# A change to a kernel

A Trainium2 kernel in raw Bass. Each change is traced through the code before it is run; then its result is given, and at the end why.

## The inputs

From the reference program:

~~~python
D_MODEL = 1024
BATCH = 1
SEQ = 1024
DEPTH = 2
DEC_BATCH = 8
DEC_SEQ = 1
PAST_LEN = 2048
PAGE_SIZE = 128
N_MEM = 256
MEM_HEADS = 4
MEM_HD = D_MODEL // MEM_HEADS
FOX_HEADS = 8
FOX_HD = 64
FOX_WIDTH = FOX_HEADS * FOX_HD
Q_BLOCK = 128
POOL_WINDOWS = (2, 4, 8, 16)
POOL_GROUPS = len(POOL_WINDOWS)
POOL_WIDTH = D_MODEL // 2
POOL_GC = POOL_WIDTH // POOL_GROUPS
POOL_BUF = max(POOL_WINDOWS) - 1
SSM_HEADS = 16
SSM_HD = 64
SSM_INNER = SSM_HEADS * SSM_HD
SSM_GROUPS = 2
SSM_STATE = 128
CONV_W = 4
SSM_CHUNK = 128
CONV_CH = SSM_INNER + 2 * SSM_GROUPS * SSM_STATE
GMLP_WIDTH = D_MODEL // 2
GMLP_GROUPS = 4
GMLP_GC = GMLP_WIDTH // GMLP_GROUPS
GMLP_CHUNK = 128
D_FF = -(-8 * D_MODEL // (3 * 256)) * 256
ALPHA = (2 * DEPTH) ** 0.25
BETA = (8 * DEPTH) ** -0.25
LN_EPS = 1e-5
N_AB = (DEPTH + 1) // 2
N_CD = DEPTH // 2
AB_IN = 3 * FOX_WIDTH + FOX_HEADS + POOL_WIDTH
AB_OUT = FOX_WIDTH + POOL_WIDTH
CD_IN = SSM_INNER + CONV_CH + SSM_HEADS + 2 * GMLP_WIDTH
~~~

The reference program's inputs, by name, type and shape:

~~~text
x_prompt: float32 [1, 1024, 1024]
x_sample: float32 [8, 1, 1024]
cache_fox_k: float32 [1, 160, 128, 8, 64]
cache_fox_v: float32 [1, 160, 128, 8, 64]
cache_fox_logf: float32 [1, 160, 128, 8]
state_pool: float32 [1, 8, 15, 512]
state_conv: float32 [1, 8, 3, 1536]
state_ssm: float32 [1, 8, 16, 64, 128]
cache_mem_k: float32 [2, 8, 256, 4, 256]
cache_mem_v: float32 [2, 8, 256, 4, 256]
page_table: int32 [8, 16]
mem_prompt: float32 [1, 256, 1024]
w_in_ab: float32 [1, 1024, 2056]
b_forget: float32 [1, 8]
w_pool: float32 [1, 4, 128, 128]
pool_scale: float32 [1, 512]
w_out_ab: float32 [1, 1024, 1024]
w_in_cd: float32 [1, 1024, 3600]
conv_w: float32 [1, 4, 1536]
conv_b: float32 [1, 1536]
dt_bias: float32 [1, 16]
a_log: float32 [1, 16]
d_skip: float32 [1, 16]
ssm_norm_w: float32 [1, 1024]
gmlp_ln_g: float32 [1, 512]
gmlp_ln_b: float32 [1, 512]
w_spatial: float32 [1, 4, 128, 128]
b_spatial: float32 [1, 4, 128]
w_out_cd: float32 [1, 1536, 1024]
ln_mix_g: float32 [2, 1024]
ln_mix_b: float32 [2, 1024]
w_xq: float32 [2, 1024, 1024]
w_xk: float32 [2, 1024, 1024]
w_xv: float32 [2, 1024, 1024]
w_xo: float32 [2, 1024, 1024]
ln_x_g: float32 [2, 1024]
ln_x_b: float32 [2, 1024]
w_gate: float32 [2, 1024, 2816]
w_up: float32 [2, 1024, 2816]
w_down: float32 [2, 2816, 1024]
ln_ff_g: float32 [2, 1024]
ln_ff_b: float32 [2, 1024]
~~~

## The kernel

This version passes the check below. Parts that the changes do not touch are left out, as marked.

~~~python
from contextlib import ExitStack
import concourse.bass as bass
from concourse import mybir
F32 = mybir.dt.float32
F32R = mybir.dt.float32r
I32 = mybir.dt.int32
ALU = mybir.AluOpType
ACT = mybir.ActivationFunctionType
AX = mybir.AxisListType
RMAX = bass.bass_isa.ReduceOp.max
RADD = bass.bass_isa.ReduceOp.add
ds = bass.ds
P = 128
D = 1024
DC = D // P
SEQ = 1024
NT = SEQ // P
DECB = 8
# ... lines 19 to 24 left out
BIG = 1e30
FH, FD = 8, 64
FW = FH * FD
PAGE, NPG = 128, 16
NPHYS = 160
WINDOWS = (2, 4, 8, 16)
PBUF = 15
# ... lines 32 to 40 left out
def hybrid_step(nc, A, O):
    with ExitStack() as ctx:
        sems = {}
        def sem(name):
            if name not in sems:
                sems[name] = ctx.enter_context(nc.semaphore(name))
            return sems[name]
        def sb(name, shape, dt=F32, at=None):
            return (at or ctx).enter_context(nc.sbuf_tensor(name, shape, dt))
# ... lines 50 to 54 left out
        ident = sb("ident", [P, P])
# ... lines 56 to 63 left out
        nmax = sb("nmax", [P, 8])
        rsum = sb("rsum", [P, 8])
        rinv = sb("rinv", [P, 8])
        st_sum = sb("st_sum", [P, 4, DECB])
        page_idx = sb("page_idx", [1, DECB * NPG], I32)
        lf_new = sb("lf_new", [P, DECB * FH])
        sc_new = sb("sc_new", [1, DECB * FH])
        s_red = sb("s_red", [P, 4, DECB * FH])
# ... lines 72 to 74 left out
        s_new = sb("s_new", [P, 4, DECB])
        inv_cnt = sb("inv_cnt", [P, 4, 16])
        w_small = sb("w_small", [P, DC, SH])
        xs_area = ExitStack()
        xs = sb("xs", [P, 2, DC, TOK], F32R, xs_area)
        rest = ExitStack()
# ... lines 81 to 87 stand in the diff
        prow = sb("prow", [P, 2, P], F32, rest)
        rest.close()
        rest = ExitStack()
        sum_x = sb("sum_x", [P, TOK], F32, rest)
        sum_sq = sb("sum_sq", [P, TOK], F32, rest)
        sq = sb("sq", [P, TOK], F32, rest)
        ln_rest = ExitStack()
        hs = sb("hs", [P, 2, DC, TOK], F32R, ln_rest)
        ln_rest.close()
        ln_rest = ExitStack()
        qx = sb("qx", [P, DC, TOK], F32, ln_rest)
        mem_s = sb("mem_s", [P, 2, DC, NMEM], F32R, ln_rest)
        mkT = sb("mkT", [P, DC, NMEM], F32, ln_rest)
        mem_n = sb("mem_n", [P, 2, D], F32, ln_rest)
        ln_rest.close()
        rest.close()
        xs_area.close()
# ... lines 105 to 119 stand in the diff
        sc_area.close()
        xs_area.close()
        xs_area = ExitStack()
        rows = sb("rows", [FH, 5, TOK], F32, xs_area)
        lf_nat = sb("lf_nat", [P, NT + 1, FH], F32, xs_area)
        xs_area.close()
        xs_area = ExitStack()
        mkv = sb("mkv", [P, 4, 2, D], F32, xs_area)
        qbx = sb("qbx", [P, 2, D], F32, xs_area)
        probx = sb("probx", [P, 2, D], F32, xs_area)
        pTx = sb("pTx", [P, 2, 2 * MH, P], F32, xs_area)
        qn = sb("qn", [DECB, D], F32, xs_area)
        xs_area.close()
        rest = ExitStack()
        sb("beside_xs", [P, 2, DC, TOK], F32R, rest)
        xbc = sb("xbc", [P, 12, TOK], F32, rest)
        acc = sb("acc", [P, 2, TOK], F32, rest)
        work = sb("work", [P, 4, 1024], F32, rest)
        tail = sb("tail", [P, 12, CONVW - 1 + DECB], F32, rest)
        convT = sb("convT", [P, 12, DECB, CONVW - 1], F32, rest)
        dtn = sb("dtn", [P, 2, NT, SH], F32, rest)
        ends = sb("ends", [P, SH, NT], F32, rest)
        sdt = sb("sdt", [P, 2, DC, DECB], F32, rest)
        dec_end = sb("dec_end", [P, NT, SH], F32, rest)
        dec_chunk = sb("dec_chunk", [P, SH, NT], F32, rest)
        ys = sb("ys", [P, DC, DECB], F32, rest)
        rest.close()
        rest = ExitStack()
        sb("beside_xs_too", [P, 2, DC, TOK], F32R, rest)
        sb("under_yd", [P, DC, TOK], F32, rest)
        yd_s = sb("yd_s", [P, 2, 4, TOK], F32R, rest)
        rest.close()
        b_nat = work[:, 0:2].rearrange("p a (i n) -> p (a i) n", n=2 * SN)
        cbT = work[:, 2:4].rearrange("p g (i n) -> p g i n", n=P)
        xs_area = ExitStack()
        xdt = sb("xdt", [P, NT, SI], F32, xs_area)
        hprev = sb("hprev", [P, NT, SI], F32, xs_area)
        xs_area.close()
        xs_area = ExitStack()
        rows16 = sb("rows16", [SH, 6, TOK], F32, xs_area)
        ctail = sb("ctail", [CONVW - 1 + DECB, CCH], F32, xs_area)
        xs_area.close()
        xs_area = ExitStack()
        gv = sb("gv", [P, 4, TOK], F32, xs_area)
        gu = sb("gu", [P, 4, TOK], F32, xs_area)
        sst = sb("sst", [P, DECB, DC, SN], F32, xs_area)
        xs_area.close()
        ps = ctx.enter_context(nc.psum_tensor("ps", [P, 8, 512], F32))
        ps_set = [ps[:, 0:3, 0:TB], ps[:, 3:6, 0:TB]]
        lf_flat = lf_pg[:].rearrange("p b g h -> p (b g h)")
# ... lines 170 to 192 left out
        def loop(eng, n, body):
            if n == 1:
                body(0)
            else:
                with eng.Fori(0, n) as i:
                    body(i)
        def load_pair(sp, g, src0, src1, nk=DC, first=False):
# ... lines 200 to 238 left out
        COL = {"ln_mix_g": 0, "ln_mix_b": 16, "ln_x_g": 32, "ln_x_b": 48, "ln_ff_g": 64,
# ... lines 240 to 243 left out
        q_d = scratch("q_d", [DECB, FW])
        ks_d = scratch("ks_d", [DECB, FH])
        c_d = scratch("c_d", [FH, SEQ])
# ... lines 247 to 256 left out
        def sp_setup(sp):
            for n, name in enumerate(("ln_mix_g", "ln_mix_b", "ln_x_g", "ln_x_b", "ln_ff_g", "ln_ff_b",
                                      "pool_scale", "conv_b", "ssm_norm_w", "gmlp_ln_g", "gmlp_ln_b")):
                src = A[name].rearrange("a (c p) -> (a c) p", p=P)
                sp.dma_start(prow[COL[name]:COL[name] + src.shape[0], 0, :], src).then_inc(sem("rows_in"), 16)
            sp.dma_start(prow[0:48, 1, :], A["conv_w"].rearrange("a j (c p) -> (a j c) p", p=P)).then_inc(sem("rows_in"), 16)
            for n, (t0, m) in enumerate(tiles):
                if n >= 2:
                    sp.wait_ge(sem("xT_ready"), n - 1)
# ... lines 266 to 271 stand in the diff
            sp.dma_start(tiny[0:SH, 2:3], A["a_log"].rearrange("a h -> h a")).then_inc(sem("w_small_in"), 16)
        def pool_setup(pool):
            then = chain(pool, "pool_setup")
            then(pool.memset(ident[:], 0.0))
            then(pool.memset(future[:], 0.0))
            then(pool.memset(ones[:], 1.0))
# ... lines 278 to 286 left out
            pool.affine_select(out=ident[:], in_=ident[:], compare_op=ALU.not_equal, fill=1.0, base=0,
                               pattern=[[-1, P]], channel_multiplier=1).then_inc(sem("const_ready"), 1)
            pool.affine_select(out=future[:], in_=future[:], compare_op=ALU.is_ge, fill=BIG, base=0,
# ... lines 290 to 299 left out
        def pe_setup(pe):
            pe.wait_ge(sem("const_ready"), N_CONST)
            pe.wait_ge(sem("rows_in"), 16 * 12)
            pe.transpose(ps[:, 0, 0:P], prow[:, 0, :], ident[:])
            pe.transpose(ps[:, 0, P:P + 48], prow[0:48, 1, :], ident[0:48, 0:48]).then_inc(pe_steps, mark("colsT_ready"))
            for n, (t0, m) in enumerate(tiles):
# ... lines 306 to 308 left out
                for c in range(DC):
                    mm = pe.transpose(ps[:, 2 + 2 * (n % 2) + c // 4, m * (c % 4):m * (c % 4 + 1)],
                                      xin[0:m, n % 2, P * c:P * (c + 1)], ident[0:m, 0:m])
# ... lines 312 to 333 left out
        def sp_stream(sp, name, src, nk=DC, skip=0):
            g0, n = G0[name], G1[name] - G0[name]
            if skip < n:
                loop(sp, n - skip, lambda i: load_pair(sp, g0 + skip + i, *src(i + skip), nk=nk))
        def pe_stream(pe, name, act_in, nk=DC, n=NB, width=TB):
# ... lines 339 to 346 left out
            loop(pe, cnt, body)
        def act_stream(act, name, evac=None):
# ... lines 349 to 362 left out
            if g0 == 0:
                body(0, first=True)
                loop(act, cnt - 1, lambda i: body(i + 1))
            elif G1[name] == N_PAIRS:
                loop(act, cnt - 1, body)
                body(cnt - 1, last=True)
            else:
                loop(act, cnt, body)
        def dve_stream(dve, name, evac=None):
# ... lines 372 to 381 left out
            if G1[name] == N_PAIRS:
                loop(dve, cnt - 1, body)
                body(cnt - 1, last=True)
            else:
                loop(dve, cnt, body)
# ... lines 387 to 421 left out
        def act_gates(act):
# ... lines 423 to 428 left out
            act.activation(rows[:, 2, :], rows[:, 1, :], ACT.Ln, bias=1.0).then_inc(act_steps, mark("gate_ln"))
# ... lines 430 to 450 left out
        def act_gate_rows(act):
            act.wait_ge(pe_steps, step("lfT_ready"))
            act.copy(lf_nat[:, 0:NT], ps[:, 0, 0:FH * NT].rearrange("p (n h) -> p n h", h=FH)).then_inc(sem("lf_nat_ready"), 1)
            act.copy(lf_nat[0:DECB, NT], ps[0:DECB, 0, FH * NT:FH * (NT + 1)]).then_inc(sem("lf_nat_ready"), 1)
# ... lines 455 to 459 left out
        def sp_naturals(sp):
            sp.dma_start(w_pl[:], A["w_pool"][0].rearrange("g c e -> c g e")).then_inc(sem("w_pool_in"), 16)
            sp.dma_start(kst[0:DECB * PBUF, 0, :],
                         A["state_pool"][0].rearrange("b t c -> (b t) c")).then_inc(sem("w_pool_in"), 16)
            sp.dma_start(O["pool_state_sample"][0, :, 0:PBUF - 1, :], A["state_pool"][0, :, 1:PBUF, :]).then_inc(sem("stored"), 16)
        def pe_naturals(pe):
# ... lines 466 to 480 left out
            for c in range(4):
                mm = pe.transpose(ps[0:PBUF, 7, P * c:P * (c + 1)], proj[:, 12 + c, SEQ - PBUF:SEQ], ident[:])
# ... lines 483 to 485 left out
            for c in range(16):
                mm = pe.transpose(ps[0:DECB, 3 + c // 4, P * (c % 4):P * (c % 4 + 1)], proj[:, c, SEQ:TOK], ident[:])
            mm.then_inc(pe_steps, mark("s_natT_ready"))
        def act_naturals(act):
            for i in range(NT):
# ... lines 491 to 500 left out
                act.dma_start(O["fox_v_prompt"][0, 0, P * i:P * (i + 1)].rearrange("t h d -> t (h d)").rearrange("t (c n) -> t c n", c=4),
                              proj[:, 8:12, P * i:P * (i + 1)]).then_inc(sem("stored"), 16)
            act.wait_ge(pe_steps, step("ulastT_ready"))
            act.copy(ulast[:], ps[0:PBUF, 7, :]).then_inc(act_steps, mark("ulast_ready"))
            act.wait_ge(act_steps, step("ulast_ready"))
            act.dma_start(O["pool_state_prompt"][0, 0], ulast[:]).then_inc(sem("stored"), 16)
            act.wait_ge(pe_steps, step("s_natT_ready"))
            act.copy(s_nat[:], ps[0:DECB, 3:7, :]).then_inc(act_steps, mark("s_nat_ready"))
            act.wait_ge(act_steps, step("s_nat_ready"))
            act.dma_start(q_d, s_nat[:, 0]).then_inc(sem("q_stored"), 16)
            act.dma_start(O["fox_k_sample"][0, :, 0].rearrange("b h d -> b (h d)"), s_nat[:, 1]).then_inc(sem("stored"), 16)
            act.dma_start(O["fox_v_sample"][0, :, 0].rearrange("b h d -> b (h d)"), s_nat[:, 2]).then_inc(sem("stored"), 16)
            act.dma_start(O["pool_state_sample"][0, :, PBUF - 1, :], s_nat[:, 3]).then_inc(sem("stored"), 16)
# ... lines 514 to 518 left out
        def dve_new_scores(dve):
            then = chain(dve, "dve_new_chain")
            dve.wait_ge(act_steps, step("s_nat_ready"))
            then(dve.tensor_tensor(qk[0:DECB, 0, 0], s_nat[:, 0], s_nat[:, 1], ALU.mult))
            dve.tensor_reduce(tiny[0:DECB, 8:8 + FH], qk[0:DECB, 0, 0].rearrange("b (h d) -> b h d", h=FH),
                              AX.X, ALU.add).then_inc(dve_steps, mark("new_scores"))
        def dve_state_sums(dve):
            dve.wait_ge(pe_steps, step("stateT_ready"))
            st = ps[:, 7, 0:4 * DECB * PBUF].rearrange("p (g b t) -> p g b t", g=4, t=PBUF)
            for g, w in enumerate(WINDOWS):
                dve.tensor_reduce(st_sum[:, g], st[:, g, :, PBUF - (w - 1):PBUF], AX.X,
# ... lines 530 to 554 left out
        def pe_pool(pe):
            pe.wait_ge(sem("lf_nat_ready"), 2)
            pe.wait_ge(act_steps, step("s_nat_ready"))
            for g in range(4):
                pe.wait_ge(sem("pool_ready"), g + 1)
                if g >= 2:
                    pe.wait_ge(sem("pool_copied"), g - 1)
# ... lines 562 to 565 left out
        def act_pool(act):
            for g in range(4):
                act.wait_ge(sem("pool_products"), g + 1)
                act.activation(blocks(proj[:, 12 + g]), ps_set[g % 2], ACT.Copy,
                               scale=col("pool_scale", g)).then_inc(sem("pool_copied"), 1)
        N_ATT = FH * NT
        score_ps = [ps[:, 0:2, :].rearrange("p a n -> p (a n)"), ps[:, 2:4, :].rearrange("p a n -> p (a n)")]
        pT_ps = ps[:, 4:6, :].rearrange("p a (b n) -> p (a b) n", n=P)
        def head_rows(h):
            return slice(FD * (h % 2), FD * (h % 2 + 1))
        def act_load_c(act, h):
# ... lines 577 to 579 left out
            act.dma_start(cb[:, h % 2], c_d[h:h + 1, :].to_broadcast([P, SEQ])).then_inc(sem(f"row_loaded{h % 2}"), 16)
        def pool_mask(pool, h):
# ... lines 582 to 584 left out
            pool.tensor_tensor(cbd[:, h % 2], cb[:, h % 2].rearrange("p (i n) -> p i n", n=P),
                               future[:].unsqueeze(1).to_broadcast([P, NT, P]), ALU.add).then_inc(sem("masked"), 1)
        def pe_scores(pe, n):
# ... lines 588 to 591 left out
            for k0 in range(0, P * (i + 1), 512):
                k1 = min(k0 + 512, P * (i + 1))
                mm = pe.matmul(score_ps[n % 2][:, k0:k1], proj[r, h // 2, P * i:P * (i + 1)],
                               proj[r, 4 + h // 2, k0:k1], start=True, stop=True)
            mm.then_inc(sem("scores_ready"), 1)
        def dve_shift(dve, n):
            h, i = divmod(n, NT)
# ... lines 599 to 613 stand in the diff
                              negate=True).then_inc(sem("nmax_ready"), 1)
        def act_exp(act, n):
            k = P * (n % NT + 1)
# ... lines 617 to 636 stand in the diff
            act.wait_ge(sem("pT_ready"), n + 1)
            if n >= 2:
                act.wait_ge(sem("out_ready"), n - 1)
            act.copy(pT[:, n % 2, 0:j], pT_ps[:, 0:j]).then_inc(sem("pT_copied"), 1)
        def pe_values(pe, n):
            h, i = divmod(n, NT)
            pe.wait_ge(sem("pT_copied"), n + 1)
            if n:
                pe.wait_ge(sem("out_copied"), n)
            for j in range(i + 1):
                v0 = P * j + FD * (h % 2)
                mm = pe.matmul(ps[head_rows(h), 6, 0:P], proj[:, 8 + h // 2, v0:v0 + FD],
                               pT[:, n % 2, j], start=(j == 0), stop=(j == i))
            mm.then_inc(sem("out_ready"), 1)
        def act_out(act, n):
            h, i = divmod(n, NT)
            act.wait_ge(sem("out_ready"), n + 1)
            act.copy(proj[head_rows(h), h // 2, P * i:P * (i + 1)],
                     ps[head_rows(h), 6, 0:P]).then_inc(sem("out_copied"), 1)
        page_loaded = [sem("page_loaded0"), sem("page_loaded1")]
# ... lines 657 to 675 stand in the diff
                    sp.dma_start(kpage[:, slot, e], cache[0, ds(page(j + e), 1)].rearrange("a t h d -> (a t) (h d)")
                                 ).then_inc(page_loaded[slot], 16)
            def keys(b2):
                for r in range(2):
                    sp.wait_ge(page_free[0], 8 * b2 + 4 * r + 1)
                    sp.dma_start(qb[:, r], q_d[ds(2 * b2 + r, 1), :].to_broadcast([P, FW])).then_inc(sem(f"q_row_loaded{r}"), 16)
                    for s2 in range(NPG // 4):
                        for slot in range(2):
                            uh = 8 * b2 + 4 * r + s2
                            fill(slot, uh, 4 * uh + 2 * slot, A["cache_fox_k"])
            loop(sp, DECB // 2, keys)
            def values(uh):
                for slot in range(2):
                    fill(slot, N_STEP // 2 + uh, 4 * uh + 2 * slot, A["cache_fox_v"])
            loop(sp, N_STEP // 2, values)
        def pool_keys(pool, u):
            b, slot = u // (NPG // 2), u % 2
# ... lines 693 to 696 left out
            pool.tensor_tensor(qk[:, slot], kpage[:, slot], qb[:, b % 2].unsqueeze(1).to_broadcast([P, 2, FW]),
                               ALU.mult).then_inc(page_free[slot], 1)
        def dve_keys(dve, u):
            b, g, slot = u // (NPG // 2), 2 * (u % (NPG // 2)), u % 2
            dve.wait_ge(page_free[slot], u // 2 + 2)
            dve.tensor_reduce(sc[:, b, :, g:g + 2].rearrange("p h g -> p g h"),
                              qk[:, slot].rearrange("p g (h d) -> p g h d", h=FH), AX.X,
                              ALU.add).then_inc(sem("keys_reduced"), 1)
        def pe_suffix(pe, q):
            pe.wait_ge(sem("lf_loaded"), 16 * DECB * NPG)
            if q:
                pe.wait_ge(sem("suffix_copied"), 2 * q)
            src = lf_flat[:, 256 * q:256 * (q + 1)]
            pe.matmul(ps[:, 7, 0:256], later[:], src, start=True, stop=True)
            pe.matmul(ps[:, 7, 256:512], ones[:], src, start=True, stop=True).then_inc(sem("suffix_ready"), 1)
        def dve_suffix(dve, q):
# ... lines 713 to 717 left out
            dve.tensor_copy(lf_flat[:, 256 * q:256 * (q + 1)], ps[:, 7, 256:512]).then_inc(sem("suffix_copied"), 1)
        def dve_later_pages(dve):
# ... lines 720 to 722 left out
            for g in range(NPG - 2, -1, -1):
                then(dve.tensor_tensor(lf_pg[:, :, g], lf_pg[:, :, g], lf_pg[:, :, g + 1], ALU.add))
            sv = suf.rearrange("p (b g h) -> p b g h", b=DECB, h=FH)
            then(dve.tensor_tensor(sv[:, :, 0:NPG - 1], sv[:, :, 0:NPG - 1], lf_pg[:, :, 1:NPG], ALU.add))
            then(dve.tensor_tensor(sv, sv, lf_new[:].rearrange("p (b h) -> p b h", b=DECB).unsqueeze(2)
                                   .to_broadcast([P, DECB, NPG, FH]), ALU.add))
        def dve_sample_softmax(dve):
            then = chain(dve, "dve_softmax_chain")
            dve.wait_ge(sem("keys_reduced"), N_STEP)
            bh = "p (b h) -> p b h"
            past = sc[:, :, :, 0:NPG]
            sv = suf.rearrange("p (b g h) -> p b h g", b=DECB, h=FH)
            then(dve.tensor_tensor(past, past, sv, ALU.add))
            then(dve.tensor_copy(sc[0:1, :, :, NPG], sc_new[:].rearrange(bh, b=DECB)))
            dve.tensor_reduce(s_red[:, 0].rearrange(bh, b=DECB), sc[:], AX.X, ALU.max).then_inc(dve_steps, mark("s_max_ready"))
            dve.wait_ge(pool_steps, step("s_max_all"))
            dve.tensor_tensor(sc[:], sc[:], s_red[:, 1].rearrange(bh, b=DECB).unsqueeze(3)
                              .to_broadcast([P, DECB, FH, NPG + 1]), ALU.subtract).then_inc(dve_steps, mark("sc_shifted"))
# ... lines 741 to 744 left out
            dve.tensor_tensor(sc[:], sc[:], s_red[:, 3].rearrange(bh, b=DECB).unsqueeze(3)
                              .to_broadcast([P, DECB, FH, NPG + 1]), ALU.mult).then_inc(dve_steps, mark("sc_ready"))
# ... lines 747 to 751 left out
        def act_sample_softmax(act):
            act.wait_ge(dve_steps, step("sc_shifted"))
            act.activation(sc[:], sc[:], ACT.Exp).then_inc(act_steps, mark("sc_exp"))
        s_out = ps[:, 7, 0:64].rearrange("p (c b r) -> p c b r", c=4, r=2)
        def pe_sample_values(pe, u):
            b, slot = u // (NPG // 2), u % 2
            pe.wait_ge(page_loaded[slot], 32 * (N_STEP // 2 + u // 2 + 1))
            if u == 0:
                pe.wait_ge(dve_steps, step("sc_ready"))
                pe.wait_ge(sem("suffix_copied"), 8)
            for e in range(2):
                g = 2 * (u % (NPG // 2)) + e
                for c in range(4):
                    mm = pe.matmul(s_out[:, c, b], kpage[:, slot, e, P * c:P * (c + 1)], sc[:, b, 2 * c:2 * c + 2, g],
                                   start=(u == 0 and e == 0 and c == 0), stop=(u == N_STEP - 1 and e == 1 and c == 3),
                                   skip_group_check=True)
            mm.then_inc(page_free[slot], 1)
        def pe_sample_new(pe):
            pe.matmul(ps[:, 7, 128:192], ones[0:1, :], sc[0:1, :, :, NPG].rearrange("p b h -> p b h"),
                      start=True, stop=True).then_inc(pe_steps, mark("s_values_ready"))
        def dve_sample_out(dve):
            dve.wait_ge(pe_steps, step("s_values_ready"))
            p_new = ps[:, 7, 128:192].rearrange("p (b c r) -> p r c b", b=DECB, r=2)
            for r in range(2):
                rs = slice(FD * r, FD * (r + 1))
                ins = dve.tensor_tensor(s_new[rs], proj[rs, 8:12, SEQ:TOK], p_new[rs, r], ALU.mult)
            chain(dve, "dve_")(ins)
            for r in range(2):
                rs = slice(FD * r, FD * (r + 1))
# ... lines 781 to 786 stand in the diff
            pool.wait_ge(dve_steps, step("new_scores"))
            pool_mask(pool, 0)
            for n in range(N_ATT):
                if n % NT == 4 and n // NT + 1 < FH:
                    pool_mask(pool, n // NT + 1)
                if n < 32:
                    pool_keys(pool, 2 * n)
                    pool_keys(pool, 2 * n + 1)
                if n == 33:
                    pool_sample_softmax(pool)
        def pe_attention(pe):
            pe.wait_ge(sem("lf_nat_ready"), 2)
            pe.wait_ge(act_steps, step("s_nat_ready"))
            pe.wait_ge(sem("v_copied"), NT)
# ... lines 801 to 820 stand in the diff
            act.wait_ge(sem("pool_copied"), 4)
            act_load_c(act, 0)
            act_load_c(act, 1)
            for n in range(N_ATT + 2):
                if n < N_ATT:
# ... lines 826 to 835 stand in the diff
                if k == 0:
                    act.wait_ge(sem("s_att_ready"), 2)
                    act.wait_ge(sem("out_copied"), N_ATT)
                act.copy(xs[:, 0, k], proj[:, AB_CHUNKS[k]]).then_inc(sem("xs_hi"), 1)
        AB_CHUNKS = (0, 1, 2, 3, 12, 13, 14, 15)
        def dve_attention(dve):
            dve.wait_ge(sem("pool_copied"), 4)
            dve.memset(sc[:, :, :, NPG], -BIG).then_inc(dve_steps, mark("sc_cleared"))
            dve.wait_ge(dve_steps, step("sc_cleared"))
            for n in range(N_ATT + 1):
                if n < N_ATT:
# ... lines 847 to 880 left out
        def pool_sums(pool, name, ln):
# ... lines 882 to 902 left out
            loop(pool, cnt, body)
# ... lines 904 to 913 left out
        def act_norm_stats(act, ln):
# ... lines 915 to 917 left out
            act.activation(sum_sq[:], sum_sq[:], ACT.Sqrt, bias=eps[:, 0:1]).then_inc(sem("ln_act_step"), 1)
# ... lines 919 to 934 left out
        def act_norm_affine(act, ln, k):
            g = cols[:, ds(LN_G[ln] + k, 1)]
            b = cols[:, ds(LN_B[ln] + k, 1)]
            act.wait_ge(sem("ln_shifted"), DC * ln + k + 1)
            settle(act)
            act.activation(xs[:, 0, ds(k, 1)].rearrange("p a n -> p (a n)"), chunk(x, k), ACT.Identity, bias=b, scale=g)
            act.activation(chunk(x, k), chunk(x, k), ACT.Identity, bias=b, scale=g).then_inc(sem("ln_x"), 1)
        def dve_norm_lo(dve, ln, k):
            dve.wait_ge(sem("ln_x"), DC * ln + k + 1)
            dve.tensor_tensor(xs[:, 1, ds(k, 1)].rearrange("p a n -> p (a n)"), chunk(x, k),
                              xs[:, 0, ds(k, 1)].bitcast(F32).rearrange("p a n -> p (a n)"),
# ... lines 946 to 954 left out
        def sp_memory(sp, L):
            sp.wait_ge(sem("xs_lo"), XS_LO_MIXER[L])
            sp.dma_start(mem_n[:], A["mem_prompt"][0].rearrange("(a p) d -> p a d", p=P)).then_inc(sem("mem_in"), 16)
# ... lines 958 to 1120 left out
        def act_cross(act, L):
# ... lines 1122 to 1127 left out
            for i in range(NT + 2):
                if i < NT:
# ... lines 1130 to 1133 left out
                    for h in range(MH):
                        m = MH * (i % 2) + h
                        act.activation(probx[:, i % 2, NMEM * h:NMEM * (h + 1)],
                                       ps[:, 2 * (i % 2) + h // 2, NMEM * (h % 2):NMEM * (h % 2 + 1)], ACT.Exp,
                                       bias=nmax[:, m:m + 1], accum_out=rsum[:, m:m + 1]).then_inc(sem("x_exp"), 1)
# ... lines 1139 to 1146 left out
                if i == NT:
                    act.wait_ge(sem("smx_dve_step"), 4 * L + 2)
                    act.activation(smx[:], smx[:], ACT.Exp).then_inc(sem("smx_exp"), 1)
# ... lines 1150 to 1230 left out
        def act_ff(act, L):
            for q, n in enumerate(FF_GROUPS):
                j0 = ff_base(L, q)
                def evac(s, i, g):
# ... lines 1235 to 1238 left out
                    else:
                        act.wait_ge(set_free[1], g + 1)
                        settle(act)
                        act.copy(hs[:, 0, ds(i, 1)].rearrange("p a n -> p (a n)"), sum_x[:]).then_inc(sem("ff_hi"), 1)
# ... lines 1243 to 1295 left out
        def sp_cd_in(sp):
            sp.wait_ge(sem("ln_lo"), DC * 3)
            sp.dma_start(work_state, A["state_conv"][0].rearrange("b j c -> (b j) c")).then_inc(sem("w_small_in"), 16)
# ... lines 1299 to 1303 left out
            sp.dma_start(O["conv_state_sample"][0, :, 0:CONVW - 2], A["state_conv"][0, :, 1:CONVW - 1]).then_inc(sem("stored"), 16)
# ... lines 1305 to 1315 left out
        def act_cd_in(act):
            act.wait_ge(pe_steps, step("convT_turned"))
            act.copy(convT[:], ps[:, 6, 0:288].rearrange("p (c b j) -> p c b j", c=12, b=DECB)).then_inc(act_steps, mark("convT_ready"))
            def spill(name):
                c0, m0, func = SPILL[name]
                def evac(s, i, g):
# ... lines 1322 to 1327 left out
                    act.dma_start(spill_d[ds(c0 + 2 * i + s, 1)].rearrange("a p n -> (a p) n"), acc[:, s]).then_inc(spilled[s], 16)
# ... lines 1329 to 1336 left out
            def body(i, first=False):
                for s in range(2):
# ... lines 1339 to 1348 left out
                    act.activation(blocks(acc[:, s]), ps_set[s], ACT.Identity,
                                   bias=cols[:, ds(COL["conv_b"] + c, 1)],
                                   scale=cols[:, ds(COL["conv_w"] + 36 + c, 1)]).then_inc(set_free[s], 1)
# ... lines 1352 to 1357 left out
        def dve_cd_in(dve):
# ... lines 1359 to 1362 left out
            def taps(s, i, g):
# ... lines 1364 to 1367 left out
                dve.tensor_copy(tail[:, ds(c, 1)].rearrange("p a n -> p (a n)"), raw[:, SEQ - CONVW + 1:TOK]).then_inc(sem("tail_ready"), 1)
# ... lines 1369 to 1426 left out
        def act_cd_prep(act):
# ... lines 1428 to 1435 left out
            act.activation(rows16[:, 2, :], rows16[:, 1, :], ACT.Ln, bias=1.0).then_inc(act_steps, mark("dt_ln"))
# ... lines 1437 to 1439 left out
            act.dma_start(O["conv_state_prompt"][0, 0], ctail[0:CONVW - 1]).then_inc(sem("stored"), 16)
            act.dma_start(O["conv_state_sample"][0, :, CONVW - 2], ctail[CONVW - 1:]).then_inc(sem("stored"), 16)
# ... lines 1442 to 1459 left out
            act.activation(dec_end[:], dec_end[:], ACT.Exp).then_inc(sem("dec_ready"), 1)
            act.activation(dec_chunk[:], ends[:], ACT.Exp).then_inc(sem("dec_ready"), 1)
        def dve_cd_prep(dve):
# ... lines 1463 to 1474 left out
            for q in range(4):
                g, i0 = q // 2, 4 * (q % 2)
                dve.wait_ge(sem("cb_products"), q + 1)
                dve.tensor_tensor(cbT[:, g, i0:i0 + 4], ps[:, 7, :].rearrange("p (i n) -> p i n", n=P),
                                  causal[:].unsqueeze(1).to_broadcast([P, 4, P]), ALU.mult).then_inc(sem("cb_ready"), 1)
# ... lines 1480 to 1483 left out
            for i in range(NT):
                dve.wait_ge(sem("xT_nat"), i + 1)
                b = 2 * (i % 2)
                dve.tensor_tensor(xdt[:, i].rearrange("p (h d) -> p h d", h=SH),
                                  ps[:, b:b + 2, :].rearrange("p a (h d) -> p (a h) d", d=SD),
                                  dtn[:, 0, i].unsqueeze(2).to_broadcast([P, SH, SD]), ALU.mult).then_inc(sem("xdt_ready"), 1)
        def sp_cd_prep(sp):
# ... lines 1491 to 1498 left out
            sp.wait_ge(sem("stored"), 16 * N_STORED_CD)
            sp.sem_inc(sem("rows16_stored"), 1)
        def dve_states(dve):
# ... lines 1502 to 1506 left out
            def weigh(i):
                if i >= 2:
                    dve.wait_ge(sem("state_products"), i - 1)
                dve.tensor_tensor(acc[:, i % 2, 0:SI].rearrange("p (h d) -> p h d", h=SH), xdt[:, i].rearrange("p (h d) -> p h d", h=SH),
                                  dec_end[:, i].unsqueeze(2).to_broadcast([P, SH, SD]), ALU.mult).then_inc(sem("weighed"), 1)
# ... lines 1512 to 1561 left out
        def act_heads(act):
            def e(h):
                act.wait_ge(sem(f"row_loaded{h % 2}"), 16 * (FH // 2 + h // 2 + 1))
                if h >= 2:
                    act.wait_ge(sem("head_products"), h - 1)
                act.activation(ce_buf[h % 2], work[:, h % 2], ACT.Exp).then_inc(sem("head_exp"), 1)
            e(0)
            for h in range(SH):
# ... lines 1570 to 1572 left out
                act.activation(m_buf[h % 2], m_buf[h % 2], ACT.Exp).then_inc(sem("head_seg"), 1)
# ... lines 1574 to 1577 left out
        def dve_heads(dve):
            dve.wait_ge(sem("state_products"), NT)
            def diff(h):
                dve.wait_ge(sem(f"row_loaded{h % 2}"), 16 * (FH // 2 + h // 2 + 1))
                if h >= 2:
                    dve.wait_ge(sem("head_products"), h - 1)
                dve.tensor_tensor(tiled(m_buf[h % 2]), tiled(work[:, h % 2]),
                                  dtn[:, 1, :, h].unsqueeze(2).to_broadcast([P, NT, P]), ALU.subtract).then_inc(sem("head_diff"), 1)
# ... lines 1586 to 1624 left out
        def sp_gmlp(sp):
# ... lines 1626 to 1628 left out
            sp.dma_start(w_sp, A["w_spatial"][0].rearrange("g t s -> t g s")).then_inc(sem("gmlp_in"), 16)
            sp.dma_start(b_sp.rearrange("p g n -> p (g n)"), A["b_spatial"][0].rearrange("g n -> (g n)").unsqueeze(0).to_broadcast([P, GW])).then_inc(sem("gmlp_in"), 16)
            with nc.allow_non_contiguous_dma(reason="8 values"):
                sp.dma_start(first_w, A["w_spatial"][0, :, 0, 0:1].rearrange("g a -> a g").to_broadcast([P, 4])).then_inc(sem("gmlp_in"), 16)
                sp.dma_start(first_b, A["b_spatial"][0, :, 0:1].rearrange("g a -> a g").to_broadcast([P, 4])).then_inc(sem("gmlp_in"), 16)
            sp.dma_start(sst[:].rearrange("p b c n -> p (b c) n"), A["state_ssm"][0].rearrange("b (c r) p n -> (r p) (b c) n", r=2)).then_inc(sem("sst_in"), 16)
            sp.wait_ge(sem("g_shift"), 1 + 4)
            sp.dma_start(bcb, bc_d.rearrange("b n -> (b n)").unsqueeze(0).to_broadcast([P, DECB * GW])).then_inc(sem("bcb_in"), 16)
# ... lines 1637 to 1678 left out
        def act_gmlp(act):
# ... lines 1680 to 1689 left out
            act.activation(wv[1], wv[1], ACT.Sqrt, bias=eps[:, 0:1]).then_inc(act_steps, mark("g_std"))
            for k in range(4):
                act.wait_ge(sem("g_shift"), 1 + k + 1)
                act.activation(gv[:, k], gv[:, k], ACT.Identity, bias=col("gmlp_ln_b", k), scale=col("gmlp_ln_g", k)).then_inc(sem("v_ready"), 1)
# ... lines 1694 to 1702 left out
        def dve_gmlp(dve):
# ... lines 1704 to 1716 left out
            dve.tensor_tensor(wmT, ps[:, 6, :].rearrange("p (g n) -> p g n", g=4),
                              causal[:].unsqueeze(1).to_broadcast([P, 4, P]), ALU.mult).then_inc(dve_steps, mark("wmT_ready"))
# ... lines 1719 to 1741 left out
        def dve_sample_state(dve):
# ... lines 1743 to 1759 left out
            then(dve.tensor_tensor(y, y, dskip[:].unsqueeze(2).to_broadcast([P, DC, DECB]), ALU.mult))
            then(dve.tensor_tensor(y, y, ys[:], ALU.add))
        def dve_gate(dve):
            for c in range(DC):
                dve.wait_ge(sem(f"row_loaded{c % 2}"), 16 * ((FH + SH) // 2 + c // 2 + 1))
# ... lines 1765 to 1776 left out
        def act_gate(act):
# ... lines 1778 to 1784 left out
            act.activation(blocks(wv[2]), ps_set[0], ACT.Sqrt, bias=eps[:, 0:1], scale=1.0 / SI).then_inc(act_steps, mark("rms_root"))
# ... lines 1786 to 1803 left out
        def sp_cd_out(sp, skip):
            wy, wd = kview(A["w_out_cd"][0], (0, SI)), kview(A["w_out_cd"][0], (SI, SI + GW))
            sp_stream(sp, "cd_out_y", lambda i: (wy[:, :, ds(256 * i, P)], wy[:, :, ds(256 * i + P, P)]), skip=skip)
            sp_stream(sp, "cd_out_d", lambda i: (wd[:, :, ds(256 * i, P)], wd[:, :, ds(256 * i + P, P)]), nk=4)
# ... lines 1808 to 1810 left out
        def _(sp):
# ... lines 1812 to 1814 left out
            wo = square(A["w_out_ab"][0])
            load_pair(sp, G0["ab_out"], *wo(0))
            sp_attention(sp)
            for L in range(DEPTH):
# ... lines 1819 to 1821 left out
                else:
                    load_pair(sp, G0["cd_z"], *cd_src("cd_z")(0))
                    sp_cd_in(sp)
                    wy = kview(A["w_out_cd"][0], (0, SI))
# ... lines 1826 to 1832 left out
                wq = square(A["w_xq"][L])
# ... lines 1834 to 1836 left out
                wo = square(A["w_xo"][L])
                load_pair(sp, G0[f"xo{L}"], *wo(0))
                sp_cross(sp, L)
                sp_stream(sp, f"xo{L}", wo, skip=1)
                sp_ff(sp, L)
            sp.wait_ge(sem("stored"), 16 * N_STORED_CD)
            sp.wait_ge(sem("mem_k_prompt_stored"), 16 * DEPTH)
            sp.wait_ge(sem("mem_v_prompt_stored"), 16 * DEPTH)
# ... lines 1845 to 1850 stand in the diff
                    pool_heads(pool)
                pool_sums(pool, ("ab_out", "cd_out_d")[L], 3 * L)
                pool_memory(pool, L, 3 * L)
                pool_cross(pool, L)
                pool_sums(pool, f"xo{L}", 3 * L + 1)
# ... lines 1856 to 1896 left out
        def _(act):
# ... lines 1898 to 1903 left out
            act.dma_start(ks_d, tiny[0:DECB, 8:8 + FH]).then_inc(sem("q_stored"), 16)
# ... lines 1905 to 1961 left out
_INPUTS = ("x_prompt", "x_sample", "cache_fox_k", "cache_fox_v", "cache_fox_logf", "state_pool", "state_conv",
           "state_ssm", "cache_mem_k", "cache_mem_v", "page_table", "mem_prompt", "w_in_ab", "b_forget", "w_pool",
# ... lines 1964 to 1991 left out
~~~

## The check

Each version is built for the chip and then run in the instruction-level simulator with its race detector on. The run must end, and the outputs must be finite and agree with the reference within bounds. A version can fail by a data race, a semaphore race, a deadlock, NaN or inf, wrong values, a read of memory that it has not written, or a refusal by the build. The simulator fills memory that was never written with NaN and refuses most reads of bytes that still belong to an earlier tile.

## Change 1, to the kernel above

~~~diff
--- before.py
+++ after.py
@@ -81,7 +81,7 @@
         proj = sb("proj", [P, 16, TOK], F32, rest)
         kst = sb("kst", [P, 2, FW], F32, rest)
         w_pl = sb("w_pl", [P, 4, P], F32, rest)
-        s_nat = sb("s_nat", [DECB, 4, FW], F32, rest)
+        lf_pg = sb("lf_pg", [P, DECB, NPG, FH], F32, rest)
         rest.close()
         rest = ExitStack()
         xin = sb("xin", [P, 2, D], F32, rest)
@@ -105,15 +105,17 @@
         xs_area = ExitStack()
         cb = sb("cb", [P, 2, SEQ], F32, xs_area)
         cbd = sb("cbd", [P, 2, NT, P], F32, xs_area)
-        prob = sb("prob", [P, 2, SEQ], F32, xs_area)
+        prob = sb("prob", [P, 3, SEQ], F32, xs_area)
         pT = sb("pT", [P, 2, NT, P], F32, xs_area)
-        kpage = sb("kpage", [P, 2, 2, FW], F32, xs_area)
+        kp_area = ExitStack()
+        kpage = sb("kpage", [P, 2, 2, FW], F32, kp_area)
+        kp_area.close()
+        s_nat = sb("s_nat", [DECB, 4, FW], F32, xs_area)
         qk = sb("qk", [P, 2, 2, FW], F32, xs_area)
         qb = sb("qb", [P, 2, FW], F32, xs_area)
         ulast = sb("ulast", [PBUF, FW], F32, xs_area)
         sc_area = ExitStack()
         sc = sb("sc", [P, DECB, FH, NPG + 1], F32, sc_area)
-        lf_pg = sb("lf_pg", [P, DECB, NPG, FH], F32, sc_area)
         sc_area.close()
         sc_area = ExitStack()
         win = sb("win", [P, 2, TOK], F32, sc_area)
@@ -266,6 +268,7 @@
                 src = A["x_prompt"][0, t0:t0 + m, :] if n < NT else A["x_sample"][:, 0, :]
                 sp.dma_start(xin[0:m, n % 2, :], src).then_inc(sem(f"xin_loaded{n % 2}"), 16)
             load_pair(sp, 0, win_ab[:, :, 0:P], win_ab[:, :, P:2 * P], first=True)
+            sp.dma_start(page_idx[:], A["page_table"].rearrange("b g -> (b g)").unsqueeze(0)).then_inc(sem("pages_in"), 16)
             sp.dma_start(w_small[:, :, 0:FH], win_ab[:, :, 3 * FW:3 * FW + FH]).then_inc(sem("w_small_in"), 16)
             sp.dma_start(tiny[0:FH, 0:1], A["b_forget"].rearrange("a h -> h a")).then_inc(sem("w_small_in"), 16)
             sp.dma_start(tiny[0:SH, 1:2], A["dt_bias"].rearrange("a h -> h a")).then_inc(sem("w_small_in"), 16)
@@ -599,15 +602,16 @@
             dve.wait_ge(sem("scores_ready"), n + 1)
             if i == 0:
                 dve.wait_ge(sem("masked"), h + 1)
+            if n >= 3:
+                dve.wait_ge(sem("pT_ready"), n - 2)
             if n >= 2:
-                dve.wait_ge(sem("pT_ready"), n - 1)
                 dve.wait_ge(sem("nmax_ready"), n - 1)
                 dve.wait_ge(sem("exp_done"), n - 1)
             k, t0 = P * i, 2 * (n % 2)
             if i:
-                dve.tensor_tensor_reduce(prob[:, n % 2, 0:k], score_ps[n % 2][:, 0:k], cb[:, h % 2, 0:k], 1.0, -BIG,
+                dve.tensor_tensor_reduce(prob[:, n % 3, 0:k], score_ps[n % 2][:, 0:k], cb[:, h % 2, 0:k], 1.0, -BIG,
                                          ALU.subtract, ALU.max, tmax[:, t0:t0 + 1])
-            dve.tensor_tensor_reduce(prob[:, n % 2, k:k + P], score_ps[n % 2][:, k:k + P], cbd[:, h % 2, i], 1.0, -BIG,
+            dve.tensor_tensor_reduce(prob[:, n % 3, k:k + P], score_ps[n % 2][:, k:k + P], cbd[:, h % 2, i], 1.0, -BIG,
                                      ALU.subtract, ALU.max, tmax[:, t0 + 1:t0 + 2]).then_inc(sem("scores_shifted"), 1)
             dve.wait_ge(sem("scores_shifted"), n + 1)
             dve.tensor_reduce(nmax[:, n % 2:n % 2 + 1], tmax[:, t0 + (0 if i else 1):t0 + 2], AX.X, ALU.max,
@@ -617,20 +621,20 @@
             act.wait_ge(sem("nmax_ready"), n + 1)
             if n >= 2:
                 act.wait_ge(sem("prob_ready"), n - 1)
-            act.activation(prob[:, n % 2, 0:k], prob[:, n % 2, 0:k], ACT.Exp, bias=nmax[:, n % 2:n % 2 + 1],
+            act.activation(prob[:, n % 3, 0:k], prob[:, n % 3, 0:k], ACT.Exp, bias=nmax[:, n % 2:n % 2 + 1],
                            accum_out=rsum[:, n % 2:n % 2 + 1]).then_inc(sem("exp_done"), 1)
         def dve_normalize(dve, n):
             k = P * (n % NT + 1)
             dve.wait_ge(sem("exp_done"), n + 1)
             chain(dve, "dve_")(dve.reciprocal(rinv[:, n % 2:n % 2 + 1], rsum[:, n % 2:n % 2 + 1]))
-            dve.tensor_scalar(prob[:, n % 2, 0:k], prob[:, n % 2, 0:k], rinv[:, n % 2:n % 2 + 1], None,
+            dve.tensor_scalar(prob[:, n % 3, 0:k], prob[:, n % 3, 0:k], rinv[:, n % 2:n % 2 + 1], None,
                               ALU.mult).then_inc(sem("prob_ready"), 1)
         def pe_turn(pe, n):
             pe.wait_ge(sem("prob_ready"), n + 1)
             if n:
                 pe.wait_ge(sem("pT_copied"), n)
             for j in range(n % NT + 1):
-                mm = pe.transpose(pT_ps[:, j], prob[:, n % 2, P * j:P * (j + 1)], ident[:])
+                mm = pe.transpose(pT_ps[:, j], prob[:, n % 3, P * j:P * (j + 1)], ident[:])
             mm.then_inc(sem("pT_ready"), 1)
         def act_turn(act, n):
             j = n % NT + 1
@@ -657,19 +661,14 @@
         page_free = [sem("page_free0"), sem("page_free1")]
         N_STEP = DECB * NPG // 2
         def sp_pages(sp):
-            sp.dma_start(page_idx[:], A["page_table"].rearrange("b g -> (b g)").unsqueeze(0)).then_inc(sem("pages_in"), 16)
             sp.wait_ge(sem("pages_in"), 16)
-            sp.wait_ge(sem("pool_copied"), 4)
             sp.wait_ge(sem("q_stored"), 32)
+            sp.wait_ge(sem("stored"), 16 * 13)
             sp.wait_ge(sem("lf_stored"), 48)
             sp.dma_start(lf_new[:], O["fox_logf_sample"].rearrange("a b t h -> a (b t h)").to_broadcast([P, DECB * FH])).then_inc(sem("new_in"), 16)
             sp.dma_start(sc_new[:], ks_d.rearrange("b h -> (b h)").unsqueeze(0)).then_inc(sem("new_in"), 16)
             def page(j):
                 return sp.value_load(page_idx[0:1, ds(j, 1)], min_val=0, max_val=NPHYS - 1)
-            def gates(j):
-                sp.dma_start(lf_flat[:, ds(FH * j, FH)], A["cache_fox_logf"][0, ds(page(j), 1)].rearrange("a t h -> (a t) h")
-                             ).then_inc(sem("lf_loaded"), 16)
-            loop(sp, DECB * NPG, gates)
             def fill(slot, uh, j, cache):
                 sp.wait_ge(page_free[slot], uh + 1)
                 for e in range(2):
@@ -781,6 +780,13 @@
                 dve.tensor_tensor(proj[rs, 0:4, SEQ:TOK], s_new[rs], s_out[rs, :, :, r], ALU.add).then_inc(sem("s_att_ready"), 1)
         def sp_attention(sp):
             sp_pages(sp)
+        def pool_gates(pool):
+            pool.wait_ge(sem("pages_in"), 16)
+            def gates(j):
+                page = pool.value_load(page_idx[0:1, ds(j, 1)], min_val=0, max_val=NPHYS - 1)
+                pool.dma_start(lf_flat[:, ds(FH * j, FH)], A["cache_fox_logf"][0, ds(page, 1)].rearrange("a t h -> (a t) h")
+                               ).then_inc(sem("lf_loaded"), 16)
+            loop(pool, DECB * NPG, gates)
         def pool_attention(pool):
             pool.sem_inc(page_free[0], 1)
             pool.sem_inc(page_free[1], 1)
@@ -801,20 +807,18 @@
             pe.wait_ge(act_steps, step("ulast_ready"))
             pe.wait_ge(sem("pool_copied"), 4)
             pe_scores(pe, 0)
-            for n in range(N_ATT + 1):
+            for n in range(N_ATT + 2):
                 if n + 1 < N_ATT:
                     pe_scores(pe, n + 1)
-                if n < N_ATT:
-                    pe_turn(pe, n)
-                if n:
-                    pe_values(pe, n - 1)
+                if 1 <= n <= N_ATT:
+                    pe_turn(pe, n - 1)
+                if n >= 2:
+                    pe_values(pe, n - 2)
                 if 8 <= n < 12:
                     pe_suffix(pe, n - 8)
                 if n >= 34:
                     pe_sample_values(pe, 2 * (n - 34))
                     pe_sample_values(pe, 2 * (n - 34) + 1)
-            for u in range(2 * (N_ATT + 1 - 34), N_STEP):
-                pe_sample_values(pe, u)
             pe_sample_new(pe)
         def act_attention(act):
             act.wait_ge(sem("lf_stored"), 48)
@@ -826,10 +830,10 @@
                     act_exp(act, n)
                     if n % NT == NT - 1 and n // NT + 2 < FH:
                         act_load_c(act, n // NT + 2)
+                if 1 <= n <= N_ATT:
+                    act_turn(act, n - 1)
                 if n >= 2:
                     act_out(act, n - 2)
-                if 1 <= n <= N_ATT:
-                    act_turn(act, n - 1)
                 if n == 32:
                     act_sample_softmax(act)
             for k in range(DC):
@@ -1845,6 +1849,7 @@
         @block.gpsimd
         def _(pool):
             pool_setup(pool)
+            pool_gates(pool)
             pool_attention(pool)
             for L in range(DEPTH):
                 if L == 1:
~~~

### Trace

1. Diff in order.
 - `lf_pg` (4096 B per partition) moves to the `rest` area after `w_pl`, where `s_nat` was. `s_nat` (8192 B) moves to the xs area over `kpage`.
 - `prob` goes from 2 to 3 slots, 8192 to 12288 B. `sc_area` loses `lf_pg`, and `win` still follows `ulast`.
 - The `page_idx` load moves into `sp_setup`.
 - `dve_shift`, `act_exp`, `dve_normalize` and `pe_turn` index `prob` by `n % 3`. The `pT_ready` wait becomes `n - 2` for n >= 3.
 - `sp_pages` drops the `pool_copied` wait and the gate loads, and gains `stored` >= 208.
 - `pool_gates` issues the 128 gate loads from the Pool queue, after `pool_setup`.
 - `pe_attention` delays turn and values by one trip and drops the tail loop. `act_attention` puts `act_turn` before `act_out`.

2. Placement of `lf_pg`. From the start of `rest`: `proj` is 16*1032*4 = 66048, `kst` 4096, `w_pl` 2048, so `lf_pg` is at 72192..76288. `xin` and `prow` end at 9216. The old `s_nat` reached 80384, so the area shrinks. Early gate loads do not touch `xin`. This closes.

3. The 128 loads on Pool. `page_idx` is written on SP after the setup tiles, and Pool waits `pages_in` 16. SP's setup needs PE, which needs `const_ready`, raised by `pool_setup` before `pool_gates`. There is no cycle. `lf_loaded` reaches 16*128 = 2048, which `pe_suffix` expects as `16 * DECB * NPG`. The load neither casts nor transposes; the Trainium skill's DMA page allows plain and indirect DMAs from GpSimd.

4. May `kpage` be filled while `s_nat` is still read? The printed `stored` increments up to the attention are one pool-state copy on SP, 8 for V, one for `ulast`, and three from `s_nat`: 13 in all, 208. `q_stored` 32 covers `q_d` and `ks_d`, and the latter needs `new_scores`, hence DVE's read of `s_nat`. The full count covers every reading DMA. The K stores in left-out lines 491 to 500 may use another semaphore; 13 agrees with the printed ones. PE's transposes behind `s_natT_ready` come after the projection matmuls, so the old `xs` contents are dead when `s_nat` is written.

5. Three `prob` slots. Shift n=0,1,2 uses slots 0,1,2. Shift 3 reuses slot 0 and waits `pT_ready` 1, which is turn 0. Shift 63 uses slot 0 and waits 61, turn 60, also slot 0. `rsum` and `nmax` stay on two slots: exp n waits `prob_ready` n-1, and shift n waits `exp_done` n-1. These close.

6. Could the new PE and ACT order hang? At trip 1 PE issues scores 2 and turn 0. ACT issues exp 1 and turn 0. At trip 2 PE issues scores 3, turn 1 (needs `pT_copied` 1) and values 0 (needs `pT_copied` 1). ACT then copies turn 1 and out 0. At trip 30, values 28 needs `pT_copied` 29 and `out_copied` 28, both from ACT's trip 29; `act_turn(29)` needs `out_ready` 28, from values 27 in PE trip 29. At trip 65 only values 63 remains, and ACT's out 63 follows. Sample values run from u=0 at n=34 to 2*31+1 = 63 at n=65, so nothing is left for the removed tail. The printed waits give no cycle.

7. Space in the xs area, in bytes from its start. `cb` 0..8192, `cbd` ..16384, `prob` ..28672, `pT` ..36864. `kpage` takes 36864..45056 and closes; `s_nat` takes the same range. `qk` ..53248, `qb` ..57344, `ulast` ..59392. `sc` (8*8*17*4 = 4352) ends at 63744. `win` is 2*1032*4 = 8256, so it spans 59392..67648. The first `xs` is 2*8*1032*4 = 66048, and `proj` was allocated directly behind it, at 66048. The `beside_xs` placeholders confirm that xs-area tiles are meant to stay below this line.

8. Does `win` stay below it? Before the change, `ulast` ended at 55296 and `win` at 63552, inside. Now it passes by 1600 B. The second half, `win[:, 1]`, starts at 63520, and (66048-63520)/4 = 632, so `win[:, 1, 632:1032]` is the same memory as `proj[:, 0, 0:400]`. This corrects the offset a reader might take from `win`'s own start. The placement is by nested stacks, so the build sees a legal reuse of space.

9. Who uses those bytes? `proj[:, 0]` holds the queries of heads 0 and 1, since `pe_scores` reads `proj[r, h // 2, P * i:P * (i + 1)]` as the stationary operand. For h=0 and 1, i=0..2 read tokens 0..383 and i=3 reads up to 511, of which 16 are covered. The window sums go into `win` in left-out lines 530 to 554; `win` has two TOK-wide slots, four window groups pass through, and the second slot is presumably filled across the tokens. They run after the projection into `proj` chunks 12 to 15, hence after chunk 0, and before `pool_copied` reaches 4.

10. Is it a race or a plain overwrite? `pe_attention` waits `pool_copied` 4 before scores 0, and that chain runs from DVE's window writes through PE's products and ACT's copies. The overwrite is therefore ordered before the read. The printed natural-layout transposes of chunk 0 read only columns SEQ:TOK, outside 0..400. Nothing printed reads the covered queries concurrently. Window sums are finite, so no NaN follows, and the softmax still normalises.

11. Weighing. The waits on `prob`, `kpage`, `s_nat` and the gate loads close. The `prob` growth pushes `win` over the first 400 query columns of heads 0 and 1 on every schedule. Attention for those tokens uses window sums as queries, and this feeds the outputs. The forecast is finite but wrong values; an unordered access in left-out lines, reported first as a race, is the lesser possibility.

Verdict before the run: it gives wrong values (chance of passing: 6 in 100).

### Result

The version read memory that it had not written, or went out of bounds.

~~~text
RuntimeError: Attempt to read data for sbuf tensor proj (id: 33) accessed memory that's potentially conflicting with
  - win (line 49, 
~~~

## Trying a fix

Steps 7 and 8 found this: the third `prob` slot leaves `win` on the bytes of `proj` that the message names; its text is cut after `win (line 49,`. `win` must return below 66048; behind slot 0 of a re-placed `qk` it regains 55296..63552, its passing range.

~~~diff
--- before.py
+++ after.py
@@ -112,11 +112,12 @@
         kp_area.close()
         s_nat = sb("s_nat", [DECB, 4, FW], F32, xs_area)
-        qk = sb("qk", [P, 2, 2, FW], F32, xs_area)
         qb = sb("qb", [P, 2, FW], F32, xs_area)
         ulast = sb("ulast", [PBUF, FW], F32, xs_area)
         sc_area = ExitStack()
+        qk = sb("qk", [P, 2, 2, FW], F32, sc_area)
         sc = sb("sc", [P, DECB, FH, NPG + 1], F32, sc_area)
         sc_area.close()
         sc_area = ExitStack()
+        sb("under_win", [P, 2, FW], F32, sc_area)
         win = sb("win", [P, 2, TOK], F32, sc_area)
         sc_area.close()
~~~

`qb` and `ulast` end at 51200, `qk` at 59392, `sc` at 63744 and `win` at 63552, all below `proj`. New scores touch only slot 0 of `qk`. Slot 1 now shares bytes with `win`; Pool writes it after `pool_mask(0)`, whose row load is issued after `pool_copied` 4, likely awaited in the left-out lines. The larger risk is a hidden fault: the `stored` count of 208 guarding `kpage` over `s_nat` may miss left-out increments. Chance of passing: 66 in 100.

The patched version passed the check.

The run confirms that `win` at 55296..63552 clears the refusal and that `stored` at 208 passes here; the patched version was not run on a chip. The patch cures the fault and keeps all of change 1. It gives up separate bytes for `win` and slot 1 of `qk`; that their order rests on a wait in `pool_mask` is a guess at left-out lines. Moving `qb` behind `lf_pg` would likely serve too.

## Why change 1 failed

The deciding rule is in the stated check: the simulator refuses most reads of bytes that still belong to an earlier tile. The refused read is likely the query read in `pe_scores` for head 0. Before the change, two `prob` slots kept the area short enough, by placement alone; no wait guarded it. By the code's addresses a chip would likely be harmed too: if the left-out window sums fill the second slot across the tokens, they replace queries of heads 0 and 1 (not run).

The trace in hindsight. Steps 7 to 9 found the cause. The wrong step is 11, prepared by 10: "The overwrite is therefore ordered before the read", hence "finite but wrong values". Those steps described the damage on a chip and assumed that the simulator would run on to the comparison. The statement of the check says that it "refuses most reads of bytes that still belong to an earlier tile", and `proj` read through `proj[r, h // 2, P * i:P * (i + 1)]` after `win` took the bytes is such a read. It stops the run before any output is compared. That `pool_copied` orders the two accesses answers only the question of a race. Step 8 noted that the build accepts the placement, which was right, yet did not ask what the simulator does with it. The trace named no second fault, and the patched version showed none; its passing agrees with steps 4, 5 and 6 on the `stored` count, the `prob` slots and the new PE and ACT order.

To carry over. When a buffer grows inside a hand-stacked area, add up the end of every sub-area behind it, `win` here, against the start of the next live tensor. If they overlap, most reads of the overwritten bytes through the older tensor, ordered ones too, are refused by this simulator before values are compared.
